# A change to a kernel

A Trainium2 kernel in Tile. Each change is traced through the code before it is run; then its result is given, and at the end why.

## The inputs

From the reference program:

~~~python
D_MODEL = 1024
BATCH = 1
SEQ = 1024
DEPTH = 1
DEC_BATCH = 8
DEC_SEQ = 8
PAST_LEN = 2048
PAGE_SIZE = 128
SSM_WIDTH = D_MODEL // 2
SSM_GROUP = 16
SSM_GROUPS = SSM_WIDTH // SSM_GROUP
SSM_STATE = 64
DT_MIN = 0.001
DT_MAX = 0.1
N_HEADS = 8
Q_LORA = 384
KV_LORA = 256
QK_NOPE = 64
QK_ROPE = 32
QK_HEAD = QK_NOPE + QK_ROPE
V_HEAD = 64
ROPE_THETA = 10000.0
ATTN_SCALE = QK_HEAD ** -0.5
Q_BLOCK = 128
D_FF = ((8 * D_MODEL // 3 + 255) // 256) * 256
PLE_DIM = 256
EPS = 1e-6
SPLIT_POINTS = (SSM_WIDTH,
                SSM_WIDTH + Q_LORA,
                SSM_WIDTH + Q_LORA + KV_LORA,
                SSM_WIDTH + Q_LORA + KV_LORA + QK_ROPE,
                SSM_WIDTH + Q_LORA + KV_LORA + QK_ROPE + D_MODEL)
D_IN = SPLIT_POINTS[-1] + D_MODEL
kernel_name = 'hybrid_s5_mla_decoder_step'
_first_inputs = setup_inputs
_narrow_inputs = setup_inputs
~~~

The reference program's inputs, by name, type and shape:

~~~text
x_prompt: float32 [1, 1024, 1024]
x_sample: float32 [8, 8, 1024]
p_prompt: float32 [1, 1, 1024, 256]
p_sample: float32 [1, 8, 8, 256]
cache_ckv: float32 [1, 160, 128, 256]
cache_kpe: float32 [1, 160, 128, 32]
state_ssm_re: float32 [1, 8, 32, 64]
state_ssm_im: float32 [1, 8, 32, 64]
page_table: int32 [8, 16]
norm_attn_g: float32 [1, 1024]
w_in: float32 [1, 1024, 3232]
q_norm_g: float32 [1, 384]
w_uq: float32 [1, 384, 8, 96]
kv_norm_g: float32 [1, 256]
w_uk: float32 [1, 256, 8, 64]
w_uv: float32 [1, 256, 8, 64]
q_norm_nope_g: float32 [1, 64]
q_norm_rope_g: float32 [1, 16]
k_norm_nope_g: float32 [1, 64]
k_norm_rope_g: float32 [1, 16]
ssm_lam_re: float32 [1, 32, 64]
ssm_lam_im: float32 [1, 32, 64]
ssm_log_dt: float32 [1, 32]
ssm_b_re: float32 [1, 32, 64, 16]
ssm_b_im: float32 [1, 32, 64, 16]
ssm_c_re: float32 [1, 32, 16, 64]
ssm_c_im: float32 [1, 32, 16, 64]
ssm_d: float32 [1, 512]
w_glu: float32 [1, 512, 512]
w_branch_a: float32 [1, 512, 1024]
w_branch_b: float32 [1, 512, 1024]
w_out: float32 [1, 1024, 1024]
norm_ffn_g: float32 [1, 1024]
w_gate: float32 [1, 1024, 2816]
w_up: float32 [1, 1024, 2816]
w_down: float32 [1, 2816, 1024]
norm_ple_g: float32 [1, 1024]
w_ple_gate: float32 [1, 1024, 1024]
w_ple: float32 [1, 256, 1024]
~~~

## The kernel

This version passes the check below. Parts that the changes do not touch are left out, as marked.

~~~python
import math
from collections import deque
from contextlib import ExitStack
import numpy as np
import concourse.bass as bass
import concourse.tile as tile
from concourse import mybir
from concourse._compat import with_exitstack
F32 = mybir.dt.float32
F32R = mybir.dt.float32r
I32 = mybir.dt.int32
AF = mybir.ActivationFunctionType
ALU = mybir.AluOpType
AX = mybir.AxisListType
PSUM = bass.MemoryType.PSUM
DRAM = bass.MemoryType.DRAM
SEQ = 1024
NB = 8
NQ = 8
NS = NB * NQ
NT = SEQ + NS
CH = ((0, 368), (368, 728), (728, 1088))
TOK = [128 * i for i in range(8)] + [NT - 128]
NTT = 9
NCHK = NT // 8
NPC = SEQ // 8
NH = 8
NPAGE = 16
NBLK = NPAGE + 1
REC = 672
FT = 22
FBLK = (4, 4, 4, 4, 3, 3)
EPS = 1e-6
SCALE = 96 ** -0.5
NEG = -1e30
MAGIC = 12582912.0
TWO_PI = 6.283185005187988
N_SLOTS = 38
WRB = 2
SW0 = 11
WT = (5, 1, 6, 4, 9, 3, 1, 17, 11)
PVLAG = 3
WQ0 = 7
WS = 1
KY = (1, 2, 1, 2)
VQ = 1
SY = (2, 1, 2, 5, 3, 2)
SQE = 1
DPW = (6, 8, 4)
ZPRE = 10
CY = (1.5,)
CW = (1, 1, 2, 4, 3, 2, 1, 2, 2, 2, 3)
QKLAG = 2
WC = (4.5, 0.5, 0, 1)
ULAG = 2
AY = (5, 1, 1)
PPS = 2
QKORD = (7, 6, 5, 4, 2, 3, 1, 0)
PTN = 4
NYP = (1, 2, 2)
ORD = 'stp'
PPG = 4
LY = (1,)
LV = 2
PSL = 2
PLD = 9
NLAG = 3
NRING = 4
NLD = 2
HT2 = NT // 2
HT4 = NT // 4
U_FF = 53
U_DN = U_FF + 2 * (FT - 1)
PROD = ((1, "a", 1), (2, "b", 1), (6, "a", 0), (7, "a", 0), (5, "c", 1), (3, "c", 0), (4, "a", 0))
class Arena:
    def __init__(self, pool, n):
        self.q = deque()
        self.total = 0
        self.tags = {}
        self.live = {}
        self.n = 0
        self.grow(pool, n)
    def get(self, shape, dt=F32, name="t"):
        if not self.q:
            raise RuntimeError("arena full: " + " ".join(sorted(self.live.values())))
        tag = self.q.popleft()
        self.n += 1
        nm = f"{name}_{self.n}"
        t = tag[0].tile(list(shape), dt, name=nm, tag=tag[1])
        self.tags[id(t)] = (tag, t)
        self.live[id(t)] = name
        return t
    def free(self, *ts):
        for t in ts:
            if isinstance(t, (list, tuple)):
                self.free(*t)
                continue
            tag, _ = self.tags.pop(id(t))
            del self.live[id(t)]
            self.q.append(tag)
    def grow(self, pool, n):
        for i in range(n):
            self.q.append((pool, f"s{self.total + i}"))
        self.total += n
def f(ap):
    return ap.bitcast(F32)
@with_exitstack
def body(ctx, tc, I, O):
    nc = tc.nc
    V, A, G, PE, SP = nc.vector, nc.scalar, nc.gpsimd, nc.tensor, nc.sync
    ctx.enter_context(tc.manual_schedule())
    cp = ctx.enter_context(tc.tile_pool(name="const", bufs=1))
    wp = ctx.enter_context(tc.tile_pool(name="wp", bufs=2))
    dr = ctx.enter_context(tc.tile_pool(name="dram", bufs=1, space=DRAM))
    cnt = [0]
    def T(pool, shape, dt=F32, name="c", tag=None, **k):
        cnt[0] += 1
        nm = f"{name}{cnt[0]}"
        return pool.tile(list(shape), dt, name=nm, tag=tag or nm, **k)
    cst = T(cp, list(I["cst"].shape), name="cst")
    col = 0
    def cslice(n):
        nonlocal col
        s = cst[:, col:col + n]
        col += n
        return s
# ... lines 127 to 147 left out
    NU = wsrc.shape[0]
    raws, his, los = {}, {}, {}
    nxt = {"load": 0, "split": 0, "blk": 0, "end": U_FF}
    def w_load():
        u = nxt["load"]
        if u < nxt["end"] and u < nxt["split"] + WRB:
            raws[u] = T(wp, [128, 8, 128], F32, "wr", tag="wr", bufs=WRB)
            SP.dma_start(raws[u], wsrc[u])
            nxt["load"] = u + 1
# ... lines 157 to 169 left out
    def w_block():
        b = nxt["blk"]
        nxt["blk"] = b + 1
        u, i = divmod(b, 8)
        if i == 0:
            while nxt["split"] <= min(u + 1, nxt["end"] - 1):
                w_split()
        return his[u][:, i, :], los[u][:, i, :]
    def w_unit():
        nxt["blk"] = -(-nxt["blk"] // 8) * 8
        w = w_block()
        u = nxt["blk"] // 8
        nxt["blk"] += 7
        return his[u].rearrange("p b c -> p (b c)"), los[u].rearrange("p b c -> p (b c)")
    side = []
    def spawn(gen, wait=0):
        side.append([gen, wait])
    def tick(n=1):
        for s in list(side):
            s[1] -= n
            if s[1] <= 0:
                try:
                    s[1] = next(s[0]) or 1
                except StopIteration:
                    side.remove(s)
    def drain():
        while side:
            tick(1000)
    sb = ctx.enter_context(tc.tile_pool(name="sb", bufs=1))
    S = Arena(sb, N_SLOTS)
    def split(hi, lo, x, g=None, leng=None):
        if g is None:
            A.activation(hi, x, AF.Copy)
            (leng or V).tensor_tensor(lo, x, f(hi), op=ALU.subtract)
        else:
            A.activation(hi, x, AF.Copy, scale=g)
            V.scalar_tensor_tensor(lo, x, g, f(hi), op0=ALU.mult, op1=ALU.subtract)
    def mm3(ps, xh, xl, first, last, w=None, chunks=CH, tk=True):
        wh, wl = w or w_block()
        for j, (a, b) in enumerate(((wh, xh), (wh, xl), (wl, xh))):
            for c, (c0, c1) in enumerate(chunks):
                PE.matmul(ps[c][:, :c1 - c0], a, b[:, c0:c1], start=first and j == 0, stop=last and j == 2)
        if tk:
            tick()
    def rsqrt(out, x, n, t1, t2):
        V.tensor_scalar(t1, x, 1.0 / n, EPS, op0=ALU.mult, op1=ALU.add)
        V.tensor_scalar(out.bitcast(I32), t1.bitcast(I32), -0.5, 1597463007.0, op0=ALU.mult, op1=ALU.add)
        for _ in range(3):
            V.tensor_tensor(t2, out, out, op=ALU.mult)
            V.scalar_tensor_tensor(t2, t2, -0.5, t1, op0=ALU.mult, op1=ALU.mult)
            V.scalar_tensor_tensor(out, t2, 1.5, out, op0=ALU.add, op1=ALU.mult)
    def small(shape, dt=F32):
        return T(cp, shape, dt, "sm", tag="sm%d" % int(np.prod(shape[1:])), bufs=2 if np.prod(shape[1:]) > 200 else 4)
    def token_sums(x, y=1):
        yield y
        p = m1()
        for t in range(NTT):
            PE.matmul(p[:, t * 2:t * 2 + 2], x[:, TOK[t]:TOK[t] + 128], ones[:, 0:2], start=True, stop=True)
        S.free(x)
        return p[:, :NTT * 2].rearrange("p (t n) -> p t n", n=2)
    def run(gen):
        try:
            while True:
                next(gen)
        except StopIteration as e:
            return e.value
    def row_bcast(psget, cols, out):
        for t0, t1 in ((0, 4), (4, 8), (8, 9)):
            p = psget()
            for t in range(t0, t1):
                PE.transpose(p[:, (t - t0) * 128:(t - t0 + 1) * 128], cols[:, t:t + 1].to_broadcast([128, 128]), ident)
            if t0 < 8:
                A.activation(out[:, t0 * 128:t1 * 128], p, AF.Copy)
            else:
                A.activation(out[:, 1024:1088], p[:, 64:128], AF.Copy)
    def stats(acc, n, out, rb, y=(1, 1, 2)):
        if len(acc) > 1:
            V.tensor_tensor(acc[0], acc[0], acc[1], op=ALU.add)
            S.free(acc[1])
        yield y[0]
        p = yield from token_sums(acc[0], y[1])
        rsqrt(out, p[:, :, 0], n, small([128, NTT]), small([128, NTT]))
        yield y[2]
        row_bcast(m1, out, rb)
    def sum_squares(k, x, acc):
        if k < 2:
            A.activation(acc[k], x, AF.Square)
        else:
            s = S.get([128, NT], name="sq")
            A.activation(s, x, AF.Square)
            V.tensor_tensor(acc[k % 2], acc[k % 2], s, op=ALU.add)
            S.free(s)
# ... lines 262 to 268 left out
    pM = ctx.enter_context(tc.tile_pool(name="psM", bufs=1, space=PSUM))
    psA = tc.tile_pool(name="psA", bufs=1, space=PSUM)
    pA = psA.__enter__()
    mi = [0]
    def d3():
        return [T(pA, [128, 512], F32, "d", tag="d", bufs=6) for _ in range(3)]
    def m1(tag=None):
        mi[0] += 1
        return T(pM, [128, 512], F32, "m", tag=tag or ("mA", "mB")[mi[0] % 2])
    onesr = T(cp, [128, 8], F32R, name="onesr")
    ind8r = T(cp, [128, 32], F32R, name="ind8r")
# ... lines 280 to 299 left out
    def u_raw(m):
        t = S.get([128, NT], name="ur")
        for c, (c0, c1) in enumerate(CH):
            A.activation(t[:, c0:c1], ps2[m][c][:, :c1 - c0], AF.Copy)
        uraw.append(t)
# ... lines 305 to 332 left out
    def mtile(evac):
        ps = d3()
        for k in range(8):
            mm3(ps, xh[k], xl[k], k == 0, k == 7)
        evac(ps)
    def ev_gate(m, dst):
        def ev(ps):
            t = S.get([128, NT], name="gt")
            for c, (c0, c1) in enumerate(CH):
                V.tensor_tensor(t[:, c0:c1], ps[c][:, :c1 - c0], Rb[:, c0:c1], op=ALU.mult)
            A.activation(t, t, AF.Sigmoid)
            G.dma_start(dst[m], t)
            S.free(t)
        return ev
    def u_store(m, src):
        t = S.get([128, 8, NCHK], name="u")
        for c, (c0, c1) in enumerate(CH):
            V.tensor_tensor(t[:, :, c0 // 8:c1 // 8].rearrange("p s j -> p j s"),
                            src[c].rearrange("p (j s) -> p j s", s=8),
                            Rb[:, c0:c1].rearrange("p (j s) -> p j s", s=8), op=ALU.mult)
        G.dma_start(uS[m].rearrange("p (s j) -> p s j", s=8), t)
        S.free(t)
    def ev_u(m):
        def ev(ps):
            if m == 2:
                for i in range(2):
                    u_store(i, [uraw[i][:, c0:c1] for c0, c1 in CH])
                    S.free(uraw[i])
            u_store(m, [ps[c][:, :c1 - c0] for c, (c0, c1) in enumerate(CH)])
        return ev
    Cab = S.get([128, 2, 32, 16], name="Cab")
    SP.dma_start(Cab, I["Cab"])
    SM = {}
    def ssm_tables():
# ... lines 367 to 369 left out
        def tiny(dt=F32):
            tn[0] += 1
            if dt is F32:
                return tp[(tn[0] - 1) // 32][:, (tn[0] - 1) % 32, :]
            return T(cp, [128, 32], dt, "tr")
        def tt(a, b, op, out=None):
            o = tiny() if out is None else out
            V.tensor_tensor(o, a, b, op=op)
            return o
        def frac(p):
            k = tiny()
            V.tensor_scalar(k, p, MAGIC, MAGIC, op0=ALU.add, op1=ALU.subtract)
            return tt(p, k, ALU.subtract)
        def fine_exp(out, x, sh):
            b = [S.get(sh, name="fe") for _ in range(4)]
            ki = S.get(sh, I32, name="fi")
            y, k, r, p = b
            V.tensor_scalar(y, x, -87.0, 88.0, op0=ALU.max, op1=ALU.min)
            V.tensor_scalar(k, y, 1.4426950408889634, MAGIC, op0=ALU.mult, op1=ALU.add)
            V.tensor_scalar(k, k, MAGIC, None, op0=ALU.subtract)
# ... lines 390 to 412 left out
        def ts(a, c):
            o = tiny()
            V.tensor_scalar(o, a, c, None, op0=ALU.mult)
            return o
# ... lines 417 to 422 left out
        V.tensor_scalar(t1h, tot, 3072.0, 3072.0, op0=ALU.add, op1=ALU.subtract)
# ... lines 424 to 431 left out
        def wrap():
            V.tensor_scalar(kk, ph, MAGIC, MAGIC, op0=ALU.add, op1=ALU.subtract)
            V.tensor_tensor(ph, ph, kk, op=ALU.subtract)
# ... lines 435 to 440 left out
        V.tensor_tensor(ph, ph, kk2, op=ALU.add)
# ... lines 442 to 444 left out
        V.tensor_scalar(ph2, ph, 0.25, None, op0=ALU.add)
        V.tensor_scalar(kk2, ph2, MAGIC, MAGIC, op0=ALU.add, op1=ALU.subtract)
        V.tensor_tensor(ph2, ph2, kk2, op=ALU.subtract)
# ... lines 448 to 462 left out
        V.tensor_scalar(Prs, Pr, sgn, None, op0=ALU.mult)
        V.tensor_scalar(Pin, Pi, -1.0, None, op0=ALU.mult)
        V.tensor_scalar(PiS, Pi, nsgn, None, op0=ALU.mult)
# ... lines 466 to 475 left out
        V.tensor_scalar(f2, fi, nsgn, None, op0=ALU.mult)
# ... lines 477 to 479 left out
        BB = S.get([128, 2, 32, 16], name="BB")
# ... lines 481 to 490 left out
    def ssm_block(q):
# ... lines 492 to 498 left out
        X = [S.get([128, 4, 9, 16], name="X") for _ in range(2)]
# ... lines 500 to 508 left out
        Y = S.get([128, 8, 8, 16], name="Y")
        Y2 = S.get([128, 8, 8, 16], name="Y2")
        by = [128, 8, 8, 16]
        V.tensor_tensor(Y, BB[:, 0, gs, None, :].to_broadcast(by), Pr[:, gs, 0:8, None].to_broadcast(by), op=ALU.mult)
        V.tensor_tensor(Y2, BB[:, 1, gs, None, :].to_broadcast(by), PiS[:, gs, 0:8, None].to_broadcast(by), op=ALU.mult)
        V.tensor_tensor(Y, Y, Y2, op=ALU.add)
# ... lines 515 to 518 left out
        for hf in range(2):
            kp = S.get([16, 4, 240], name="kp")
            G.memset(kp[:, :, 0:112], 0.0)
            p = m1()
            for i in range(4):
                g = 4 * hf + i
# ... lines 525 to 530 left out
            if WS & 1:
                yield 1
            p = m1()
            for i in range(4):
                PE.transpose(p[:, i * 128:(i + 1) * 128], Y[:, 4 * hf + i].rearrange("p s c -> p (s c)"), ident)
# ... lines 536 to 546 left out
        V.tensor_tensor(Tc, Ac, Bc, op=ALU.mult)
        V.tensor_tensor(t1, As, Bs, op=ALU.mult)
        V.tensor_tensor(Tc, Tc, t1, op=ALU.subtract)
        yield 1
        V.tensor_tensor(Ts, As, Bc, op=ALU.mult)
        V.tensor_tensor(t2, Ac, Bs, op=ALU.mult)
        V.tensor_tensor(Ts, Ts, t2, op=ALU.add)
# ... lines 554 to 558 left out
        for g in range(0, 8, 3):
            n = min(3, 8 - g)
            p = m1()
            for i in range(n):
                PE.matmul(p[:, i * NCHK:(i + 1) * NCHK], Mi[:, g + i, :], ug[:, g + i, :], start=True, stop=True)
# ... lines 564 to 570 left out
        def rot(src):
            V.tensor_tensor(f3(t1), src, f3(Tc), op=ALU.mult)
            V.tensor_tensor(f3(t2)[0:64], src[64:128], f3(Ts)[64:128], op=ALU.mult)
            V.tensor_tensor(f3(t2)[64:128], src[0:64], f3(Ts)[0:64], op=ALU.mult)
        rot(vp)
        V.tensor_tensor(t1, t1, t2, op=ALU.add)
# ... lines 577 to 592 left out
        V.tensor_tensor(e1, e1, e2, op=ALU.add)
# ... lines 594 to 597 left out
        for g in range(0, 8, 3):
            n = min(3, 8 - g)
            p = m1()
            for i in range(n):
                o = p[:, i * NCHK:(i + 1) * NCHK]
# ... lines 603 to 628 left out
    def ssm_all():
        yield from ssm_tables()
        for q in range(4):
            yield from ssm_block(q)
        S.free(SM["st"], SM["ct"], SM["pw"], SM["pw2"], SM["BB"], spA, Cab)
        SP.dma_start(O["ssm"], fin)
# ... lines 635 to 642 left out
    def ev_kv(ps):
        t = S.get([128, NT], name="kvr")
        for c, (c0, c1) in enumerate(CH):
            V.tensor_tensor(t[:, c0:c1], ps[c][:, :c1 - c0], Rb[:, c0:c1], op=ALU.mult)
        kvr.append(t)
    def ev_kr(ps):
        for j in range(2):
            t = S.get([48, NT], name="kpr")
            for c, (c0, c1) in enumerate(CH):
                V.tensor_tensor(t[:, c0:c1], ps[c][64 * j:64 * j + 48, :c1 - c0], Rb[64 * j:64 * j + 48, c0:c1],
                                op=ALU.mult)
            kpr.append(t)
# ... lines 655 to 673 left out
    def q_stats():
        pq = yield from token_sums(qacc[0], 3)
        r2 = small([128, NTT])
        V.tensor_tensor(r2, Rt, Rt, op=ALU.mult)
        V.tensor_tensor(r2, r2, pq[:, :, 0], op=ALU.mult)
        rsqrt(F1, r2, 384, small([128, NTT]), small([128, NTT]))
        V.tensor_tensor(F1, F1, Rt, op=ALU.mult)
        V.tensor_tensor(F2, F1, F1, op=ALU.mult)
# ... lines 682 to 686 left out
    def kv_latent():
# ... lines 688 to 694 left out
        for k in range(2):
# ... lines 696 to 704 left out
            yield 2
            pc = m1()
            PE.transpose(pc[:, 0:128], c[:, NT - 128:NT], ident)
            kc = slice(128 * k, 128 * k + 128)
# ... lines 709 to 713 left out
    KR = {}
# ... lines 715 to 721 left out
        V.tensor_tensor(r, x, cs[0], op=ALU.mult)
        G.tensor_tensor(sw, sw, cs[1], op=ALU.mult)
        yield 2
        V.tensor_tensor(r, r, sw, op=ALU.add)
# ... lines 726 to 759 left out
    def head_sums(sqs, out, y):
# ... lines 761 to 768 left out
        yield y
        p = m1()
        for t in range(NTT):
            PE.transpose(p[:, t * 8:(t + 1) * 8], row[:, TOK[t]:TOK[t] + 128], ident[0:8, 0:8])
# ... lines 773 to 777 left out
    def sq_split(x, ind):
        k = x.shape[0]
        hl = [S.get([k, NT], F32R, "sq") for _ in range(2)]
        split(hl[0], hl[1], x)
        S.free(x)
        sqs.extend((y, ind) for y in hl)
# ... lines 784 to 799 left out
    def k_rows():
        for t0 in (0, 4):
            p = m1()
            for t in range(4):
                PE.transpose(p[0:8, t * 128:(t + 1) * 128], rk[:, t0 + t, :], ident)
            cs = slice(t0 * 128, t0 * 128 + 512)
            split(rkr[0][:, cs], rkr[1][:, cs], p[0:8])
    def rk_rows(t0, hx):
        p = m1()
        for j in range(2):
            PE.matmul(p, hx, rkr[j][:, t0 * 128:t0 * 128 + 512], start=j == 0, stop=j == 1)
        return p
    def k_scale(m):
        for t0 in (0, 4):
            cs = slice(t0 * 128, t0 * 128 + 512)
            V.tensor_tensor(Kraw[m][:, cs], Kraw[m][:, cs], rk_rows(t0, hxr[:, 128 * m:128 * m + 128]), op=ALU.mult)
    def k_rope(r):
        x = S.get([128, SEQ], name="kr")
        for t0 in (0, 4):
            cs = slice(t0 * 128, t0 * 128 + 512)
            V.tensor_tensor(x[:, cs], kgt[:, cs], rk_rows(t0, hxr[:, 256 * r:256 * r + 256:2]), op=ALU.mult)
        yield 1
        h = S.get([128, SEQ], F32R, "krh")
        l = S.get([128, SEQ], F32R, "krl")
        split(h, l, x)
        for i, y in enumerate((h, l)):
            SP.dma_start(krS[i, r], f(y))
        S.free(x, h, l)
    Qraw = []
    HT = {}
# ... lines 830 to 837 left out
        V.scalar_tensor_tensor(Ql, q, g_qnope, f(Qh), op0=ALU.mult, op1=ALU.subtract)
# ... lines 839 to 843 left out
        (G if m else V).tensor_tensor(Kl, kk, f(Kh), op=ALU.subtract)
# ... lines 845 to 863 left out
    def k_side():
        yield from head_sums(sqs, ssk, KY[0])
        rsqrt(rk, ssk, 96, small([128, NTT, 8]), small([128, NTT, 8]))
        yield KY[1]
        k_rows()
# ... lines 869 to 878 left out
    def first_pair():
        while not Qraw or not {"qrope", "k0"} <= flags:
            yield 1
        yield from pair_prep(0)
        flags.add("prep")
# ... lines 884 to 925 left out
    V.tensor_tensor(ssq, ssq, F2[:, :, None].to_broadcast(b98), op=ALU.mult)
    rsqrt(rq, ssq, 96, small([128, NTT, 8]), small([128, NTT, 8]))
    V.scalar_tensor_tensor(rq, rq, SCALE, F1[:, :, None].to_broadcast(b98), op0=ALU.mult, op1=ALU.mult)
    nrq = T(cp, [128, NTT, 8], name="nrq")
    V.tensor_scalar(nrq, rq, -1.0, None, op0=ALU.mult)
    psA.__exit__(None, None, None)
    psC = tc.tile_pool(name="psC", bufs=1, space=PSUM, reuse_waits="tile")
# ... lines 933 to 935 left out
    def p_set(j):
        P = [S.get([128, 1024], name="P") for _ in range(4)]
        Pa.append(P)
        Pt.append([P[0][:, 0:128], P[1][:, 0:256], P[2][:, 0:384], Px[:, 512 * j:512 * j + 512], P[2][:, 384:1024],
                   P[1][:, 256:1024], P[0][:, 128:1024], P[3][:, 0:1024]])
    p_set(0)
    idr = T(cp, [128, 128], F32R, name="idr", tag="idr")
    A.activation(idr, ident, AF.Copy)
    cmr = T(cp, [128, 128], F32R, name="cmr", tag="cmr")
    A.activation(cmr, cmask, AF.Copy)
    Vt = []
    wuvh, wuvl = (w.rearrange("p (k c) -> p k c", k=2) for w in w_unit())
    def values(t):
        p = T(pC, [128, 512], F32, "PT", tag="PT", bufs=2)
        for k in range(2):
            for j, (a, b) in enumerate(((ch, wuvh), (ch, wuvl), (cl, wuvh))):
                PE.matmul(p, a[k][:, t * 128:(t + 1) * 128], b[:, k, :], start=k == 0 and j == 0, stop=k == 1 and j == 2)
        v = S.get([128, 8, 128], F32R, "V")
        Vt.append(v)
        yield
        pv = p.rearrange("p (h d) -> p h d", h=8)
        A.activation(v[:, :, 0:64], pv, AF.Copy)
        V.tensor_tensor(v[:, :, 64:128], pv, f(v)[:, :, 0:64], op=ALU.subtract)
    ptn = [0]
    def qk(h, i):
        Qh, Ql, Kh, Kl = HT[h]
        n = (i + 1) * 128
        s = T(pC, [128, 1024], F32, "S", tag="S", bufs=2)
        q0 = i * 128
        for c0 in range(0, n, 512):
            c1 = min(n, c0 + 512)
            for j, (a, b) in enumerate(((Qh, Kh), (Qh, Kl), (Ql, Kh))):
                PE.matmul(s[:, c0:c1], a[0:96, q0:q0 + 128], b[0:96, c0:c1], start=j == 0, stop=j == 2 and c1 < n)
        PE.matmul(s[:, q0:q0 + 128], idr, cmr, start=False, stop=True)
        sm = T(cp, [128, 4], F32, "sm4", tag="sm4", bufs=8)
        V.tensor_reduce(sm[:, 0:1], s[:, :n], axis=AX.X, op=ALU.max)
        V.tensor_tensor(sm[:, 1:2], sm[:, 0:1], nrq[:, i, h:h + 1], op=ALU.mult)
        for _ in range(QKLAG):
            yield
        P = Pt[h % 2][i]
        A.activation(P, s[:, :n], AF.Exp, bias=sm[:, 1:2], scale=rq[:, i, h:h + 1], accum_out=sm[:, 2:3])
        V.reciprocal(sm[:, 3:4], sm[:, 2:3])
        G.tensor_scalar(P, P, sm[:, 3:4], 1.0, op0=ALU.mult, op1=ALU.mult)
    outs = {}
    def pv(h, g, kt):
        last = 4 * g + 3
        if kt == 0:
            outs[g] = m1("mA" if g == 1 else "mB")
        o = outs[g]
        c0 = max(kt - 4 * g, 0) * 128
        if h == NH - 1 and kt % 2:
            p = T(pC, [128, 1024], F32, "S", tag="S", bufs=2)[:, 0:512]
        else:
            p = T(pC, [128, 512], F32, "PT", tag="PT", bufs=2)
        for i in range(max(kt, 4 * g), last + 1):
            j = (i - 4 * g) * 128
            PE.transpose(p[:, j:j + 128], Pt[h % 2][i][:, kt * 128:(kt + 1) * 128], ident)
        hl = ptb[ptn[0] % PTN]
        ptn[0] += 1
        split(hl[:, 0, c0:], hl[:, 1, c0:], p[:, c0:])
        for _ in range(PVLAG):
            yield
        for j in range(2):
            PE.matmul(o[:, c0:], Vt[kt][:, h, :], hl[:, j, c0:], start=kt == 0 and j == 0, stop=kt == last and j == 1)
        if kt == last:
            yield
            t = S.get([64, 2, 512], name="bo")
            A.activation(t[:, 0], o[64:128], AF.Copy)
            V.tensor_tensor(t[:, 1], o[0:64], t[:, 0], op=ALU.add)
            SP.dma_start(boS[h // 2][64 * (h % 2):64 * (h % 2) + 64, g * 512:(g + 1) * 512], t[:, 1])
            S.free(t)
    def window(h):
        qs_ = [(3 * n + WC[0], qk(h + 1, n)) for n in QKORD] if h + 1 < NH else []
        ps_ = []
        for g in (1, 0):
            for kt in range(4 * g + 4):
                ps_.append((1.7 * (4 - max(kt - 4 * g, 0)) + WC[1], g, kt))
        ps_ = [(c, pv(h, g, kt)) for c, g, kt in ps_] if h >= 0 else [(24, values(t)) for t in range(8)]
        qt, pt_ = sum(c for c, _ in qs_) or 1, sum(c for c, _ in ps_) or 1
        qd = pd = 0.0
        while qs_ or ps_:
            if h < 0:
                if "prep" not in flags and not ps_:
                    tick()
                    continue
                isq = qs_ and "prep" in flags and (not ps_ or len(qs_) * VQ >= len(ps_))
            else:
                isq = qs_ and (not ps_ or (qd + qs_[0][0] * WC[2]) / qt <= (pd + ps_[0][0] * WC[3]) / pt_)
            if isq:
                c, g = qs_.pop(0)
                qd += c
            else:
                c, g = ps_.pop(0)[0:2]
                pd += c
            next(g)
            step()
            active.append(g)
            tick()
    active = deque()
    def step():
        for _ in range(len(active)):
            x = active.popleft()
            if next(x, active) is not active:
                active.append(x)
    npool = I["recT"].shape[0] // 128
    recN, recT = (I[k].rearrange("(n p) r -> n p r", p=128) for k in ("recN", "recT"))
    pti = T(cp, [1, 128], I32, name="pti")
    SP.dma_start(pti, I["pt"])
    NP = NB * NPAGE
    rawT, rawN = {}, {}
    ldn = [0]
    def page_load(n):
        while ldn[0] < min(n, NP):
            p = ldn[0]
            ldn[0] += 1
            reg = SP.value_load(pti[0:1, p:p + 1], min_val=0, max_val=npool - 1)
            if p % 2 == 0:
                rawT[p // 2] = S.get([128, 2, 416], name="rawT")
            if p % 4 == 0:
                rawN[p // 4] = S.get([128, 4, 256], name="rawN")
            SP.dma_start(rawT[p // 2][:, p % 2], recT[bass.ds(reg, 1)].rearrange("o p r -> (o p) r"))
            SP.dma_start(rawN[p // 4][:, p % 4], recN[bass.ds(reg, 1)].rearrange("o p r -> (o p) r"))
    def d_prep():
        wuk = S.get([128, 2, 512], name="wuk")
        SP.dma_start(wuk, I["wuk"])
        wT = [S.get([64, 4, 256], name="wukT") for _ in range(2)]
        for i in range(2):
            SP.dma_start(wT[i], I["wukT"][:, 4 * i:4 * i + 4])
        page_load(4)
        knew = T(cp, [128, 128], F32R, name="knew")
        A.activation(knew, kst, AF.Copy)
        V.tensor_tensor(knew[64:128], kst[64:128], f(knew)[64:128], op=ALU.subtract)
        p = T(pC, [128, 1024], F32, "S", tag="S", bufs=2)[:, 0:512]
        for h in range(NH):
            PE.transpose(p[:, h * 64:(h + 1) * 64], rq[64:128, 8, h:h + 1].to_broadcast([64, 128]), ident[64:128, 64:128])
        V.scalar_tensor_tensor(qs, qs, g_k96, p[0:96].rearrange("p (h t) -> p h t", h=8), op0=ALU.mult, op1=ALU.mult)
        yield DPW[1]
        qtil = S.get([128, 2, NB, NH, NQ], name="qtil")
        p2 = T(pC, [128, 1024], F32, "S", tag="S", bufs=2)
        for k in range(2):
            p = p2[:, 512 * k:512 * k + 512]
            for h in range(NH):
                PE.matmul(p[:, h * 64:h * 64 + 64], wT[h // 4][:, h % 4, k * 128:(k + 1) * 128], qs[0:64, h, :],
                          start=True, stop=True)
            yield 1
        for k in range(2):
            p = p2[:, 512 * k:512 * k + 512]
            A.activation(qtil[:, k].rearrange("p b h q -> p h b q"), p.rearrange("p (h b q) -> p h b q", h=8, b=8), AF.Copy)
        S.free(wT)
        wuA = S.get([128, 2, 2, 256], F32R, name="wuA")
        split(wuA[:, :, 0], wuA[:, :, 1], wuk[:, :, 0:256])
        yield 1
        WB = [S.get([128, 2, 384], F32R, "WB") for _ in range(2)]
        for k in range(2):
            split(WB[k][:, 0, 64:320], WB[k][:, 1, 64:320], wuk[:, k, 256:512])
        S.free(wuk)
        yield 1
        qrf = S.get([32, NB, NH, NQ], name="qrf")
        G.tensor_copy(qrf.rearrange("p b h q -> p h b q"), qs[64:96].rearrange("p h (b q) -> p h b q", b=8))
        qrs = S.get([128, NB, 64], F32R, name="qrs")
        qf = qrf.rearrange("p b h q -> p b (h q)")
        G.tensor_copy(qrs[0:32], qf)
        G.tensor_tensor(qrs[32:64], qf, f(qrs)[0:32], op=ALU.subtract)
        G.tensor_copy(qrs[64:96], f(qrs)[0:32])
        G.tensor_copy(qrs[96:128], f(qrs)[32:64])
        S.free(qrf)
        DP.update(wuA=wuA, WB=WB, qtil=qtil, qrs=qrs, knew=knew)
        yield DPW[2]
        DP.update(olat=S.get([128, 2, NH, NB, NQ], name="olat"))
        page_load(8)
        for g in range(PSL):
            pair_split(g)
    ppn = []
    tts, kss_ = {}, {}
    st_ = {}
    DP = {}
    nat, fold2 = [], []
    def nat_ring():
        A.activation(cnat[:, 0, 256:258], ones[:, 0:2], AF.Copy)
        for _ in range(NRING):
            n = S.get([128, 2, 2, 258], F32R, "nat")
            nat.append(n)
            for i in range(2):
                A.activation(n[:, 0, i, 256:258], ones[:, 0:2], AF.Copy)
        fold2.append(T(cp, [128, 128], name='fold2', tag='kst'))
        for i in range(2):
            V.tensor_copy(fold2[0][:, 64 * i:64 * i + 64], fold)
    def chain(b, q=1):
        s, ms, kss, _ = st_.pop(b)
        r, t1, t2 = (T(cp, [128, NPAGE, 8], name="rs", tag="rs%d" % i) for i in range(3))
        V.tensor_tensor(ms, ms, kss[:, :, None].to_broadcast([128, NPAGE, 8]), op=ALU.add)
        V.tensor_scalar(t1, ms, 1.0 / 96, EPS, op0=ALU.mult, op1=ALU.add)
        V.tensor_scalar(r.bitcast(I32), t1.bitcast(I32), -0.5, 1597463007.0, op0=ALU.mult, op1=ALU.add)
        for i in range(3):
            if i:
                yield CW[i - 1] * q
            V.tensor_tensor(t2, r, r, op=ALU.mult)
            V.scalar_tensor_tensor(t2, t2, -0.5, t1, op0=ALU.mult, op1=ALU.mult)
            V.scalar_tensor_tensor(r, t2, 1.5, r, op0=ALU.add, op1=ALU.mult)
        sv = s[:, 0:NPAGE].rearrange("p b (h q) -> p (b h) q", h=8)
        V.tensor_tensor(sv, sv, r.rearrange("p b h -> p (b h)")[:, :, None].to_broadcast([128, NPAGE * 8, 8]), op=ALU.mult)
        yield CW[2] * q
        mx = small([128, 64])
        V.tensor_reduce(mx, s.rearrange("p b c -> p c b"), axis=AX.X, op=ALU.max)
        yield CW[3] * q
        p = m1("mA")
        PE.transpose(p[0:64, 0:128], mx, ident)
        m2 = small([64, 1])
        V.tensor_reduce(m2, p[0:64, 0:128], axis=AX.X, op=ALU.max)
        yield CW[4] * q
        p = m1("mA")
        PE.transpose(p[:, 0:64], m2.to_broadcast([64, 128]), ident[0:64, 0:64])
        V.tensor_tensor(s, s, p[:, None, 0:64].to_broadcast([128, NBLK, 64]), op=ALU.subtract)
        yield CW[5] * q
        A.activation(s, s, AF.Exp)
        yield CW[6]
        PP = []
        def weights(j):
            PP.append(S.get([128, 8, 128], F32R, "PP"))
            split(PP[j][:, :, 0:64], PP[j][:, :, 64:128], s[:, 8 * j:8 * j + 8], leng=G)
        weights(0)
        pn = ppn[b % 2]
        split(pn[:, 0:64], pn[:, 64:128], s[:, 16])
        yield CW[7]
        o = T(pD, [128, 512], F32, "c", tag="c", bufs=1) if b in (0, 2, 4) else m1("mB")
        def pv(i):
            if i < NPAGE:
                st, mv = PP[i // 8][:, i % 8], nat[(8 * b + i // 2) % NRING][:, :, i % 2]
            else:
                st, mv = pn, cnat
            for j in range(2):
                n = 258 - 2 * j
                PE.matmul(o[:, 0:n], st, mv[:, j, 0:n], start=i == 0 and j == 0, stop=i == NBLK - 1 and j == 1)
        for g in range(8 + NLAG):
            if g < 8:
                n = nat[(8 * b + g) % NRING]
                x = rawN[4 * b + g // 2][:, 2 * (g % 2):2 * (g % 2) + 2]
                split(n[:, 0, :, 0:256], n[:, 1, :, 0:256], x, leng=V if q > 1 and g % LV else G)
                if g % 2:
                    S.free(rawN.pop(4 * b + g // 2))
            if g == PPG:
                weights(1)
                S.free(s)
            if g >= NLAG:
                pv(2 * (g - NLAG))
                pv(2 * (g - NLAG) + 1)
                if g == NLAG + 3:
                    S.free(PP[0])
                if b == NB - 1 and g - NLAG >= 8 - NRING:
                    S.free(nat[(8 * b + g - NLAG) % NRING])
            yield LY[g % len(LY)] if q > 1 else NYP[g % len(NYP)]
        pv(NPAGE)
        S.free(PP[1])
        dn = small([128, 2])
        V.tensor_copy(dn, o[:, 256:258])
        yield CW[8]
        p = m1("mA")
        PE.matmul(p[:, 0:2], fold2[0], dn, start=True, stop=True)
        rs = small([128, 1])
        V.reciprocal(rs, p[:, 0:1])
        yield CW[9]
        ob = small([128, 256])
        A.activation(ob, o[:, 0:256], AF.Copy, scale=rs)
        yield CW[10]
        p = m1("mA")
        for k in range(2):
            PE.matmul(p[:, k * 64:(k + 1) * 64], ob[:, k * 128:(k + 1) * 128], fold, start=True, stop=True)
        A.activation(DP["olat"][:, :, :, b, :], p[:, 0:128].rearrange("p (k h q) -> p k h q", k=2, h=8), AF.Copy)
    def pair_split(g):
        if g >= NP // 2:
            return
        b, i = divmod(2 * g, NPAGE)
        ra = rawT.pop(g)
        t = S.get([128, 2, 2, 256], F32R, "T")
        split(t[:, 0], t[:, 1], ra[:, :, 0:256])
        if i == 0:
            s = S.get([128, NBLK, 64], name="s")
            sk = small([128, 64])
            SP.dma_start(sk, I["smask"][:, 64 * b:64 * b + 64])
            st_[b] = (s, T(cp, [128, NPAGE, 8], name="ms", tag="ms", bufs=2), small([128, NPAGE]), sk)
            cs = slice(320 * (b % 2), 320 * (b % 2) + 64)
            for k in range(2):
                w = DP["WB"][k]
                split(w[:, 0, cs], w[:, 1, cs], DP["qtil"][:, k, b].rearrange("p h q -> p (h q)"))
        if g % 2 == 0:
            kss_[g // 2] = S.get([128, 4, 128], F32R, "ks")
        ks, kr = kss_[g // 2][:, 2 * (g % 2):2 * (g % 2) + 2], ra[:, :, 288:416]
        A.activation(ks, kr, AF.Copy)
        V.tensor_tensor(ks[64:128], kr[64:128], f(ks)[64:128], op=ALU.subtract)
        kq = T(cp, [128, 2, 32], name="kq", tag="kq", bufs=2)
        for j in range(2):
            A.activation(kq[:, j], ra[:, j, 256:288], AF.Square, accum_out=st_[b][2][:, i + j:i + j + 1])
        S.free(ra)
        tts[g] = t
    for h in range(-1, NH):
        if h == NH - 2:
            spawn(d_prep(), DPW[0])
        if h == NH - 1:
            S.free(Pa[0])
        window(h)
        if h < 0:
            drain()
            S.free(ch, cl)
            p_set(1)
            ptb.extend(S.get([128, 2, 512], F32R, "pt") for _ in range(PTN))
        if h + 1 < NH:
            S.free(HT[h + 1])
        if h < 5 and h % 2:
            spawn(pair_prep((h + 1) // 2 + 1), 1)
    while active:
        step()
    drain()
    S.free(Vt, Pa[1], Px, ptb)
    psC.__exit__(None, None, None)
    psD = tc.tile_pool(name="psD", bufs=1, space=PSUM, reuse_waits="tile")
    pD = psD.__enter__()
    def score(b, th, tl, kk, pa=None):
        p = T(pD, [128, 512], F32, "b", tag="b", bufs=3)
        wc = slice(64 * (b % 2), 64 * (b % 2) + 320)
        wq = slice(320 * (b % 2), 320 * (b % 2) + 64)
        qc = slice(256 * (b % 2), 256 * (b % 2) + 64)
        for k in range(2):
            for j, (a, w) in enumerate(((th, 0), (th, 1), (tl, 0))):
                first = k == 0 and j == 0
                st = a[:, k * 128:(k + 1) * 128]
                if pa is not None:
                    PE.matmul(pa, st, wuA[:, k, w], start=first, stop=k == 1 and j == 2)
                    PE.matmul(p[:, 0:320], st, WB[k][:, w, wc], start=first, stop=False)
                else:
                    PE.matmul(p[:, qc], st, WB[k][:, w, wq], start=first, stop=False)
        PE.matmul(p[:, qc], kk, qrs[:, b], start=False, stop=True)
        return p[:, qc], p[:, 64 - 64 * (b % 2):320 - 64 * (b % 2)]
    pas = {}
    def page(n):
        b, i = divmod(n, NPAGE)
        s, ms, _, sk = st_[b]
        t, ks = tts[n // 2], kss_[n // 4]
        if n % 2 == 0:
            pas[0] = T(pD, [128, 512], F32, "a", tag="a", bufs=2)
        pa = pas[0][:, 256 * (n % 2):256 * (n % 2) + 256]
        pq, pk = score(b, t[:, 0, i % 2], t[:, 1, i % 2], ks[:, i % 4], pa)
        if i % 2 == 1:
            S.free(tts.pop(n // 2))
        if i % 4 == 3:
            S.free(kss_.pop(n // 4))
        yield
        sq = sqb[n % 4]
        A.activation(sq[:, 0], pa, AF.Square)
        A.activation(sq[:, 1], pk, AF.Square)
        V.tensor_reduce(ms[:, i], sq.rearrange("p a (h d) -> p (a h) d", d=64), axis=AX.X, op=ALU.add)
        A.activation(s[:, i], pq, AF.Copy)
        if i == NPAGE - 1:
            pq, _ = score(b, cnew[:, 0].rearrange("p k t -> p (k t)"), cnew[:, 1].rearrange("p k t -> p (k t)"), knew)
            sv = s[:, 16].rearrange("p (h q) -> p h q", h=8)
            V.tensor_tensor(sv, pq.rearrange("p (h q) -> p h q", h=8),
                            rk[:, 8, :, None].to_broadcast([128, 8, 8]), op=ALU.mult)
            V.tensor_tensor(s[:, 16], s[:, 16], sk, op=ALU.add)
            spawn(chain(b) if b < NB - 1 else last_chain(), 1)
    zh, zl, bh, bl = [], [], [], []
    def load_split(src, hs, ls, n, nk=4):
        xs = []
        for k in range(nk):
            xs.append(S.get([128, NT], name="x"))
            SP.dma_start(xs[k], src[k])
        yield n
        for k in range(nk):
            hs.append(S.get([128, NT], F32R, "h"))
            ls.append(S.get([128, NT], F32R, "l"))
            split(hs[k], ls[k], xs[k])
            S.free(xs[k])
            yield 1
    peS = T(dr, [8, 128, NT], name="peS")
    def last_chain():
        yield from chain(NB - 1, CY[0])
        yield from d_end()
    def d_end():
        olat = DP["olat"]
        wuv = S.get([128, 2, 512], name="wuv")
        SP.dma_start(wuv, I["wuv"])
        yield 3
        p = m1()
        for h in range(NH):
            for k in range(2):
                PE.matmul(p[0:64, h * 64:(h + 1) * 64], wuv[:, k, h * 64:(h + 1) * 64],
                          olat[:, k, h].rearrange("p b q -> p (b q)"), start=k == 0, stop=k == 1)
        bos = S.get([64, 512], name="bos")
        A.activation(bos, p[0:64], AF.Copy)
        for h in range(NH):
            SP.dma_start(bx[h // 2][64 * (h % 2):64 * (h % 2) + 64, SEQ:NT], bos[:, h * 64:(h + 1) * 64])
        S.free(bos, wuv, olat)
        yield 3
        for k in range(4):
            split(bh[k][:, SEQ:NT], bl[k][:, SEQ:NT], bx[k][:, SEQ:NT])
        S.free(bx)
    bx = []
    def b_load():
        for k in range(4):
            bx.append(S.get([128, NT], name="x"))
            SP.dma_start(bx[k][:, 0:SEQ], boS[k][:, 0:SEQ])
        yield 6
        for k in range(4):
            bh.append(S.get([128, NT], F32R, "h"))
            bl.append(S.get([128, NT], F32R, "l"))
            split(bh[k][:, 0:SEQ], bl[k][:, 0:SEQ], bx[k][:, 0:SEQ])
            yield 2
    ppn.extend(T(cp, [128, 128], F32R, name="ppn", tag=t) for t in ("idr", "cmr"))
    wuA, WB, qrs, knew = (DP[k] for k in ("wuA", "WB", "qrs", "knew"))
    sqt = [S.get([128, 2, 2, 256], name="sqd") for _ in range(2)]
    nat_ring()
    sqb = [x[:, i] for x in sqt for i in range(2)]
    for n in range(NP):
        page_load(n + PLD)
        g = page(n)
        next(g)
        for o in ORD:
            if o == "p" and n % 2 == 0 or o == "P" and n % 2 == 1:
                pair_split(n // 2 + PSL)
            if o == "s":
                step()
            if o == "t":
                tick()
        active.append(g)
        if n == NP - ZPRE:
            spawn(load_split(zS, zh, zl, 2), 1)
    step()
    S.free(sqt, wuA, WB, DP["qtil"], qrs)
    spawn(b_load(), 14)
    psD.__exit__(None, None, None)
    psE = tc.tile_pool(name="psE", bufs=1, space=PSUM, reuse_waits="tile")
    pA = psE.__enter__()
    ah, al = [], []
    for m in range(4):
        z = S.get([128, NT], name="z")
        SP.dma_start(z, zS[m])
        ps = d3()
        for k in range(4):
            mm3(ps, zh[k], zl[k], k == 0, k == 3)
        s = S.get([128, NT], name="s")
        h = S.get([128, NT], F32R, "ah")
        l = S.get([128, NT], F32R, "al")
        for c, (c0, c1) in enumerate(CH):
            A.activation(s[:, c0:c1], ps[c][:, :c1 - c0], AF.Sigmoid)
        V.tensor_tensor(s, s, z, op=ALU.mult)
        split(h, l, s)
        ah.append(h)
        al.append(l)
        S.free(s, z)
    S.free(zh, zl)
    def branch(m, xh_, xl_, gsrc, ps=None):
        gate = S.get([128, NT], name="gate")
        SP.dma_start(gate, gsrc[m])
        if ps is None:
            ps = d3()
            for k in range(4):
                mm3(ps, xh_[k], xl_[k], k == 0, k == 3)
        for c, (c0, c1) in enumerate(CH):
            V.tensor_tensor(gate[:, c0:c1], ps[c][:, :c1 - c0], gate[:, c0:c1], op=ALU.mult)
        return gate
    two = [d3(), d3()]
    ws = [w_block() for _ in range(8)]
    for k, m in [(k, m) for m in range(2) for k in range(3)] + [(3, 0), (3, 1)]:
        mm3(two[m], ah[k], al[k], k == 0, k == 3, w=ws[4 * m + k])
    for m in range(8):
        t = branch(m, ah, al, gaS, two[m] if m < 2 else None)
        G.dma_start(maS[m], t)
# ... lines 1401 to 1408 left out
        V.tensor_tensor(t, t, ma, op=ALU.add)
# ... lines 1410 to 1419 left out
    def sumsq(k, x, e):
        if k < 2:
            a = S.get([128, NT], name="acc")
            A.activation(a, x, AF.Square)
            acc.append(a)
        else:
            s = S.get([128, NT], name="sq")
            A.activation(s, x, AF.Square)
            a = acc[k % 2 if len(acc) > 1 else 0]
            e.tensor_tensor(a, a, s, op=ALU.add)
            S.free(s)
# ... lines 1431 to 1455 left out
    def x_load(n):
        for _ in range(n):
            xr.append(S.get([128, NT], name="x"))
            SP.dma_start(xr[-1], xS[len(xr) - 1])
# ... lines 1460 to 1467 left out
    def first_mm():
        ps = d3()
        for k in range(8):
            mm3(ps, uh[k], ul[k], k == 0, k == 7)
        return ps
    def first_scaled(ps, t):
        for c, (c0, c1) in enumerate(CH):
            V.tensor_tensor(t[:, c0:c1], ps[c][:, :c1 - c0], Rb[:, c0:c1], op=ALU.mult)
    def first_norm(m):
        V.scalar_tensor_tensor(xr[m], xr[m], g_ffn[:, m:m + 1], Rb, op0=ALU.mult, op1=ALU.mult)
# ... lines 1478 to 1489 left out
    V.tensor_tensor(gt_, gt_, ut_, op=ALU.mult)
# ... lines 1491 to 1494 left out
    def ff_load(t, what="gu"):
        if t < FT:
            if "g" in what:
                rg[t] = T(wp, [128, 8, 128], F32, "rg", tag="wr", bufs=WRB)
                SP.dma_start(rg[t], wsrc[U_FF + 2 * t - 2])
            if "u" in what:
                ru[t] = T(wp, [128, 8, 128], F32, "ru", tag="wh")
                SP.dma_start(ru[t], wsrc[U_FF + 2 * t - 1])
# ... lines 1503 to 1507 left out
        def put(i, x):
            w = W[t, i] = S.get([128, 2, 4, 128], F32R, "w")
            split(w[:, 0], w[:, 1], x)
# ... lines 1511 to 1521 left out
        V.tensor_tensor(a21, a11, a21, op=ALU.subtract)
# ... lines 1523 to 1538 left out
        def hi(i, x):
            o = S.get([128, 2, HT2], F32R, "o")
            A.activation(o[:, 0], x, AF.Copy)
            ops[i].append(o)
        def lo(i, p, x):
            o = ops[i][p]
            V.tensor_tensor(o[:, 1], x, f(o)[:, 0], op=ALU.subtract)
# ... lines 1546 to 1582 left out
    def upto(gen, i):
        while next(gen) != i:
            pass
# ... lines 1586 to 1614 left out
    def h_load(d):
        ts = range(f0s[d], f0s[d] + FBLK[d])
        x = [S.get([128, NT], name="hx") for _ in ts]
        for i, t in enumerate(ts):
            SP.dma_start(x[i], hS[t])
        yield 6
        for i, t in enumerate(ts):
            hh[t] = S.get([128, NT], F32R, "hh")
            hl[t] = S.get([128, NT], F32R, "hl")
            split(hh[t], hl[t], x[i])
            S.free(x[i])
            yield 2
    for t in range(1, FT):
# ... lines 1628 to 1632 left out
        P = S.get([128, 2, HT2], name="P")
# ... lines 1634 to 1667 left out
            def prepare():
                if start:
                    if n < 3:
                        next(wts)
                        upto(toks, PROD[n + 4][0])
                    for _ in range((0, 0, 0, 2, 1, 1, 2)[n]):
                        next(wnext, 0)
                elif n == 0:
                    next(wts, 0)
                else:
                    next(wnext, 0)
# ... lines 1679 to 1708 left out
    def norm_in(k, x, g):
        h = S.get([128, NT], F32R, "xh")
        l = S.get([128, NT], F32R, "xl")
        split(h, l, x, g[:, k:k + 1])
        xh.append(h)
        xl.append(l)
        sumsq(k, x, V if k > 5 else G)
# ... lines 1716 to 1736 left out
    def pe_load():
        if len(pe) < 8:
            t = S.get([128, NT], name="pe")
            SP.dma_start(t, peS[len(pe)])
            pe.append(t)
    def gate_mm(m):
        ps = d3()
        for k in range(8):
            mm3(ps, xh[k], xl[k], k == 0, k == 7)
        return ps
# ... lines 1747 to 1768 left out
def _consts():
# ... lines 1770 to 1789 left out
    cols.append(np.tile(j[None], (128, 1)))
# ... lines 1791 to 1796 left out
    pos = np.concatenate([np.arange(SEQ), np.tile(2048 + np.arange(NQ), NB)]).astype(np.float32)
    inv = np.float32(10000.0) ** (-np.arange(16, dtype=np.float32) / np.float32(16))
    ang = (pos[:, None] * inv[None, :]).astype(np.float64)
    cos = np.tile(np.cos(ang).T, (8, 1)).astype(np.float32)
    sin = np.tile(np.sin(ang).T, (8, 1)).astype(np.float32)
    hexp = (np.arange(8)[:, None] == np.arange(512)[None] // 64).astype(np.float32)
    return cst, np.stack([cos, sin]), m.reshape(128, -1).astype(np.float32), hexp
def _blocks(w, ncols=128):
    k, m = w.shape
    return w.reshape(k // 128, 128, m // 128, 128).transpose(2, 0, 1, 3).reshape(-1, 128, 128)
def _pack(i):
# ... lines 1808 to 1850 left out
    cols.append(np.tile(qr_g, 8)[:, None])
    cols.append(np.tile(kr_g, 8)[:, None])
    cols.append(np.tile(g("q_norm_nope_g"), 2)[:, None])
    cols.append(np.tile(g("k_norm_nope_g"), 2)[:, None])
# ... lines 1855 to 1858 left out
    ld = np.tile(g("ssm_log_dt")[None, :], (128, 1))
# ... lines 1860 to 1871 left out
    kT = np.tile(kp.transpose(0, 2, 1), (1, 4, 1))
# ... lines 1873 to 1875 left out
_DRAM_OUTS = {"y": (8, 128, NT), "ckv": (2, 128, NT), "kpe": (2, 16, NT), "ssm": (128, 32, 9)}
def kernel(**inputs):
# ... lines 1878 to 1881 left out
    for name, a in _pack(inputs).items():
        arrays[f"in_{name}_dram"] = a
        ins[name] = nc.dram_tensor(f"in_{name}_dram", a.shape, mybir.dt.from_np(a.dtype), kind="ExternalInput").ap()
    for name, shape in _DRAM_OUTS.items():
        outs[name] = nc.dram_tensor(f"out_{name}_dram", shape, F32, kind="ExternalOutput").ap()
# ... lines 1887 to 1901 left out
~~~

## The check

Each version is built for the chip and then run in the instruction-level simulator with its race detector on. The run must end, and the outputs must be finite and agree with the reference within bounds. A version can fail by a data race, a semaphore race, a deadlock, NaN or inf, wrong values, a read of memory that it has not written, or a refusal by the build. The simulator fills memory that was never written with NaN and refuses most reads of bytes that still belong to an earlier tile. Tile gives a tile its slot at its first write; tiles of one tag take their slots in the order in which the code first writes them, while other ready work may be reordered; a deadlock over slots is found when the kernel is built.

## Change 1, to the kernel above

~~~diff
--- before.py
+++ after.py
@@ -1136,7 +1136,11 @@
         V.tensor_tensor(sv, sv, r.rearrange("p b h -> p (b h)")[:, :, None].to_broadcast([128, NPAGE * 8, 8]), op=ALU.mult)
         yield CW[2] * q
         mx = small([128, 64])
-        V.tensor_reduce(mx, s.rearrange("p b c -> p c b"), axis=AX.X, op=ALU.max)
+        mx1 = small([128, 64])
+        V.tensor_reduce(mx1, s[:, 8:NBLK].rearrange("p b c -> p c b"), axis=AX.X, op=ALU.max)
+        yield q
+        V.tensor_reduce(mx, s[:, 0:8].rearrange("p b c -> p c b"), axis=AX.X, op=ALU.max)
+        V.tensor_tensor(mx, mx, mx1, op=ALU.max)
         yield CW[3] * q
         p = m1("mA")
         PE.transpose(p[0:64, 0:128], mx, ident)
@@ -1189,7 +1193,7 @@
         dn = small([128, 2])
         V.tensor_copy(dn, o[:, 256:258])
         yield CW[8]
-        p = m1("mA")
+        p = o[:, 384:512]
         PE.matmul(p[:, 0:2], fold2[0], dn, start=True, stop=True)
         rs = small([128, 1])
         V.reciprocal(rs, p[:, 0:1])
@@ -1197,7 +1201,6 @@
         ob = small([128, 256])
         A.activation(ob, o[:, 0:256], AF.Copy, scale=rs)
         yield CW[10]
-        p = m1("mA")
         for k in range(2):
             PE.matmul(p[:, k * 64:(k + 1) * 64], ob[:, k * 128:(k + 1) * 128], fold, start=True, stop=True)
         A.activation(DP["olat"][:, :, :, b, :], p[:, 0:128].rearrange("p (k h q) -> p k h q", k=2, h=8), AF.Copy)
~~~

### Trace

1. Hunks.
 - Hunk 1: `chain` gains `mx1 = small([128, 64])` (tag `sm64`, 4 buffers). It takes two partial maxima over `s[:, 8:NBLK]` and `s[:, 0:8]`, combines them on `V`, and adds `yield q`.
 - Hunk 2: the fold sum goes to `p = o[:, 384:512]`, columns 384:386 of `o`'s bank, instead of an `mA` tile.
 - Hunk 3: the second `p = m1("mA")` goes. The two fold matmuls write `o[:, 384:512]`, read by the `olat` copy.

2. Maxima. Blocks 8..16 (9) and 0..7 (8) cover all 17. `s[:, 0:16]` comes from the page copies and is scaled by `sv`; `s[:, 16]` is written before `spawn(chain(b)...)`. All of it is written before the reductions. `mx1` is written, then `mx`, then both are combined in place element for element. The same-engine dependencies are tracked by Tile. Values match the old maximum.

3. Does `sm64` run out? Its users are `sk` (one per batch), `mx1` and `mx`. First writes by page iteration: sk0 in preparation, sk1 at about 13, mx1_0 at 20, mx_0 at 21, sk2 at about 29, mx1_1 at 36, mx_1 at 37. sk2 can take the slot of sk0, last read after page 15. mx1_1 and mx_1 can take the slots of mx1_0 and mx_0, long dead. Four slots suffice.

4. Does `start=True` in `o`'s bank damage the sum? The Trainium skill's PSUM page says it clears bits, not data, over the bank. The group in columns 0:258 has ended at `pv(NPAGE)`, and no later matmul accumulates there. `ob` still reads intact data. Columns 384:512 are inside the 512-column tile and disjoint from 0:258.

5. Bank conflicts in one chain: `dn` copy, fold matmul, `reciprocal`, `ob`, two matmuls, `olat` copy. Each depends on the previous one through `dn`, `p`, `rs` or `ob`, so no two engines meet in the bank.

6. How long does `o` live now? Its last use was the `ob` read; now it is the final `olat` copy, preceded by PE writes. Ticks come once per page, then once per `mm3`. A chain starts at T = 16b+16, since `step()` spawns it before `tick()`.
 Resume points now, for q=1: +1, +2, +4, +5 (new), +9, +12, +14, +15, +17 (g=0). With `NYP` = 1,2,2: g1 +18, g2 +20, g3 +22, g4 +23, g5 +25, g6 +27, g7 +28, g8 +30, g9 +32, g10 +33, `pv(NPAGE)` +35. Then fold sum +37, `ob` +39, final matmuls +42.
 `o` is first written at g=3 (`NLAG`), +22, and last used at +42: 20 ticks, against a 16-tick chain spacing.

7. Who shares a slot? `c` serves b = 0, 2, 4, spaced 32 ticks: the next first write is at 54 > 42. `mB` serves 1, 3, 5, 6, 7. Pairs 1→3 and 3→5 are also 32 apart. Chain 4 starts at 80 and ends at 122, inside `psD`'s life.

8. Pair 5→6: T5 = 96, T6 = 112. Chain 6 first writes its `mB` tile at 112+22 = 134. Chain 5 issues its fold sum at 133, `ob` at 135, and the final matmuls into its own `mB` tile at 138. The page loop's last tick is 127, so 134 is the seventh `mm3` tick of the `zh` loop and 138 the eleventh. No printed `drain()` lies between, and any extra tick advances both chains alike.

9. Was this overlap harmless before? Old numbers: chain 6's first write at 133, chain 5's fold sum at 132, `ob` at 134. The PE waited only for `ob` on ACT, whose inputs came from PE work issued earlier at 132. The `zh` loop's sigmoids come after its fourth and eighth ticks (131, 135), so none lay between. That wait could end.

10. Now chain 6's `pv(0)` on the PE needs chain 5's `o` released. The release needs `PE.matmul(p[:, k * 64:...], ob..., fold)` and the `olat` copy, and that matmul is issued on the same PE four ticks later. The skill states that matmuls start and complete in program order. Under `tc.manual_schedule()` the written order holds on the PE, so the later matmul stands behind the one waiting for it. Could `bufs` help? `pM` has `bufs=1`, and `mB` is one bank. Nothing breaks the cycle.

11. Pair 6→7, q=1.5. Resume steps of 2, 2, 3, 2, 6, 5, 3, 1, 2 put g=0 at +24 and g=3 at +27, i.e. 155. Chain 6 ends at 154. This pair clears by one tick.

12. Arena: `rawN` and `s` are freed one tick later. The total depends on left-out parts and cannot be formed; it remains a minor risk.

13. Weighing: values, bits and `sm64` hold. The extended life of `o` crosses chain 6's first write in `mB`, with the releasing PE work behind the waiting PE work. The forecast is a deadlock over the `mB` slot, found at build. The residual doubt is whether the builder could move the ready chain 5 matmuls ahead.

Verdict before the run: it deadlocks (chance of passing: 14 in 100).

### Result

The version deadlocked.

~~~text
DeadlockException: Deadlock detected!
Tile wr975_11357 (needed by I-11358, InstDMACopy from kernel.py::155) is waiting for a slot of tag 'wr' of pool 'wp' (bufs=2); all of that tag's slots are held by wr330_4073, wr957_11193.
Tile m961_11230 (needed by I-11312, InstMatmult from kernel.py::1172) is waiting for a slot of tag 'mB' of pool 'psM' (bufs=1); all of that tag's slots are held by m916_10690.
If the tiles on a line above must be live at the same time, raise bufs= for their tag or give some of them another tag.
  line 1890, in kernel: with tile.TileContext(nc) as tc:
~~~

## Trying a fix

Step 10 found this: `m961_11230` is chain 6's `o`, `I-11312` its first `pv` matmul, and `m916_10690` chain 5's `o` in `mB`. The `wr975_11357` line is likely a consequence. The final fold matmuls must leave `o`, so only the deleted `p = m1("mA")` returns.

~~~diff
--- before.py
+++ after.py
@@ -1202,4 +1202,5 @@
         A.activation(ob, o[:, 0:256], AF.Copy, scale=rs)
         yield CW[10]
+        p = m1("mA")
         for k in range(2):
             PE.matmul(p[:, k * 64:(k + 1) * 64], ob[:, k * 128:(k + 1) * 128], fold, start=True, stop=True)
~~~

Chain 5's last PE write into `o` becomes the fold sum at 133, before chain 6's `pv(0)` at 134. The releasing `ob` copy is issued at 135, ahead of chain 6's g=4 split, since chain 5 stands earlier in `side`. The split maxima and the fold sum in `o` stay. Default `m1()` parity is kept, with eight calls fewer than originally. A slot deadlock hidden so far, from the later `rawN` frees, is the remaining risk. Chance of passing: 85 in 100.

The patched version passed the check.

The run confirms that the order 133, 134, 135 gets through the one slot with the fold sum left in `o`; the patched version was not run on a chip. It cures the fault for the check and gives up the change's third hunk in all eight chains. "must leave `o`" is too broad: the counts show that clash only for chain 5, so a condition on `b == 5` is a narrower place, untested.

## Why change 1 failed

A tag with one slot passes to its next holder only after the last use of the present one, and under `tc.manual_schedule()` work on PE stays in written order. The message shows the wait for the slot, and the deadlock bears out the written order on PE. Before the change the folds used `mA`, so the last use of `o` was the ACT read into `ob`, which depended only on a fold sum already issued on PE. The added `yield q` delays both chains alike.

On a chip. The build stops while the instructions are being ordered, so no program exists and nothing reaches a chip.

The trace in hindsight. The forecast was right, with the real cause: steps 8 and 10 decide it, and 134 against 138 recounts correctly.

Step 11 is false: "put g=0 at +24" should be +26 (2+2+3+2+6+5+3+1+2), so "155" is 157, and "clears by one tick" is three.

Step 3 is loose: `sk1` "at about 13" is 12 and `sk2` "at about 29" is 28, which does not change its close.

Step 10 rested on `tc.manual_schedule()` keeping PE work in written order; the deadlock fits this and settles the doubt in step 13. The arena doubt of step 12 is settled by the patched version, which has the same `yield q` and passed. Step 12's "one tick later" holds for the chains with q=1; in chain 7 the added yield of 1.5 costs two ticks.

To carry over. When scratch results move from their own PSUM tag into the tail of a one-slot accumulator tile, recount its last use for every pair of overlapping generators that share the tag. Check whether the last use, or any work that it depends on, stands behind the next holder's first write on the same engine, or behind work on another engine that waits for that write.
